# A change to a kernel

A Trainium2 kernel in raw Bass for eight cores. Each change is traced through the code before it is run; then its result is given, and at the end why.

## The inputs

From the reference program:

~~~python
D_MODEL = 1024
BATCH = 1
SEQ = 1024
DEPTH = 1
CHUNK = 64
HEAD_DIM = 64
A_HEADS = 8
A_KV_HEADS = 2
A_GROUP = A_HEADS // A_KV_HEADS
A_WINDOW = 128
A_WINDOW_CHUNKS = A_WINDOW // CHUNK
B_HEADS = 4
Q_BLOCK = 128
C_WIDTH = 512
CONV_WIDTH = 3
D_FF = -(-8 * D_MODEL // (3 * 256)) * 256
A_WIDTH = A_HEADS * HEAD_DIM
B_WIDTH = B_HEADS * 2 * HEAD_DIM
N_BRANCH = 3
SPLIT_SIZES = (A_HEADS * HEAD_DIM, A_KV_HEADS * HEAD_DIM, A_KV_HEADS * HEAD_DIM,
               B_HEADS * 2 * HEAD_DIM, B_HEADS * 2 * HEAD_DIM, B_HEADS * 2 * HEAD_DIM,
               C_WIDTH, C_WIDTH, C_WIDTH)
SPLIT_POINTS = tuple(int(v) for v in np.cumsum(SPLIT_SIZES)[:-1])
IN_WIDTH = sum(SPLIT_SIZES)
ALPHA = (2 * DEPTH) ** 0.25
BETA = (8 * DEPTH) ** -0.25
NEG = -1e30
EPS = 1e-5
kernel_name = 'hybrid_chunk_causal_encoder'
_drawn_inputs = setup_inputs
def setup_inputs(seed: int = 0) -> dict:
    key = jax.random.key(seed)
    ks = jax.random.split(key, 20)
    f32 = jnp.float32
    nrm = lambda k, shape, scale: jax.random.normal(k, shape, f32) * scale
    return {
        'x': nrm(ks[0], (BATCH, SEQ, D_MODEL), 1.0),
        'w_in': nrm(ks[1], (DEPTH, D_MODEL, IN_WIDTH), D_MODEL ** -0.5),
        'sink': nrm(ks[2], (DEPTH, A_HEADS), 0.5),
        'lam_q1': nrm(ks[3], (DEPTH, HEAD_DIM), 0.1),
        'lam_k1': nrm(ks[4], (DEPTH, HEAD_DIM), 0.1),
        'lam_q2': nrm(ks[5], (DEPTH, HEAD_DIM), 0.1),
        'lam_k2': nrm(ks[6], (DEPTH, HEAD_DIM), 0.1),
        'subln_g': 1.0 + nrm(ks[7], (DEPTH, 2 * HEAD_DIM), 0.02),
        'conv_w': nrm(ks[8], (DEPTH, CONV_WIDTH, C_WIDTH), CONV_WIDTH ** -0.5),
        'w_branch': nrm(ks[9], (DEPTH, N_BRANCH, A_WIDTH, D_MODEL), BETA * A_WIDTH ** -0.5),
        'w_gate': nrm(ks[10], (DEPTH, D_MODEL, N_BRANCH * D_MODEL), D_MODEL ** -0.5),
        'b_gate': nrm(ks[11], (DEPTH, N_BRANCH * D_MODEL), 0.01),
        'w_out': nrm(ks[12], (DEPTH, D_MODEL, D_MODEL), BETA * D_MODEL ** -0.5),
        'ln1_g': 1.0 + nrm(ks[13], (DEPTH, D_MODEL), 0.02),
        'ln1_b': nrm(ks[14], (DEPTH, D_MODEL), 0.01),
        'w_ffn_in': nrm(ks[15], (DEPTH, D_MODEL, 2 * D_FF), D_MODEL ** -0.5),
        'w_ffn_down': nrm(ks[16], (DEPTH, D_FF, D_MODEL), BETA * D_FF ** -0.5),
        'ln2_g': 1.0 + nrm(ks[17], (DEPTH, D_MODEL), 0.02),
        'ln2_b': nrm(ks[18], (DEPTH, D_MODEL), 0.01),
    }
def setup_inputs(seed=0):
    import zlib
    import numpy as np
    out = dict(_drawn_inputs(seed))
    spreads = {}
    factors = {'sink': 200.0,
     'lam_q1': 8.0,
     'lam_k1': 8.0,
     'lam_q2': 200.0,
     'lam_k2': 5.06,
     'subln_g': 28.799,
     'b_gate': 8.0,
     'ln1_b': 5.487,
     'ln2_g': 23.878,
     'ln2_b': 48.138}
    for name, (base, spread) in spreads.items():
        noise = np.random.default_rng([zlib.crc32(name.encode()), seed]).standard_normal(out[name].shape)
        drawn = base * np.exp(spread * noise) if base else spread * noise
        out[name] = __import__('jax').numpy.asarray(drawn.astype(out[name].dtype))
    for name, factor in factors.items():
        out[name] = (out[name] * factor).astype(out[name].dtype)
    return out
~~~

## The kernel

This version passes the check below. Parts that the changes do not touch are left out, as marked.

~~~python
import math
import numpy as np
import concourse.bass as bass
from concourse import mybir
from concourse.alu_op_type import AluOpType as ALU
from contextlib import ExitStack
F32 = mybir.dt.float32
F32R = mybir.dt.float32r
BF16 = mybir.dt.bfloat16
ACT = mybir.ActivationFunctionType
CORES = 8
PART = 128
HALF = 512
TOKENS = 1024
OWN = TOKENS // CORES
WIDTH = 1024
KT = WIDTH // PART
CHUNK = 64
CHUNKS = TOKENS // CHUNK
HEAD = 64
A_HEADS = 8
A_GROUP = 4
A_KEYS = 3 * CHUNK
B_HEADS = 4
C_TILES = 4
TAPS = 3
HALO = TAPS - 1
BRANCH_KT = 4
D_FF = 2816
FF_COLS = 256
FF_STEPS = D_FF // FF_COLS
X_PIECES = 4
X_COLS = TOKENS // X_PIECES
FIRST_PIECES = 4
QUARTERS = 4
QUARTER = WIDTH // QUARTERS
PIECES = [range(0, 2), range(2, 3), range(3, 4)]
ALPHA = 2.0 ** 0.25
EPS = 1e-5
LAMBDA_INIT = 0.8 - 0.6 * math.exp(-0.3 * 0)
Q_SCALE = -(HEAD ** -0.5)
RMS_SHIFT = 2.0 ** -20
MASKED = 1e32
COL_QA = 0
COL_KA = A_HEADS * HEAD
COL_QB = COL_KA + 4 * HEAD
COL_KB = COL_QB + HALF
COL_VB = COL_KB + HALF
COL_CB = COL_VB + HALF
COL_CC = COL_CB + HALF
COL_CU = COL_CC + HALF
BLOCK = 2048
RING = 6
SPLIT_BUFFERS = 3
EARLY = 2
MORE = 2
UNITS = [(2, 0), (2, 1), (0, 0), (1, 0), (0, 1), (1, 1)]
class Script:
    def __init__(self):
        self.blocks, self.left, self.split = [], [], []
        self.steps = []
        self.hi_steps, self.lo_steps = 0, 0
        self.hi_buffer, self.hi_before = {}, {}
        self.queue = [(n, None) for n in range(SPLIT_BUFFERS + MORE)]
        self.away = True
        self.write()
        last = len(self.split)
        self.steps = [step for step in self.steps if step[0] not in ("hi", "lo") or step[1] < last]
    def do(self, *steps):
        self.steps += steps
    def his(self, most=RING):
        for _ in range(min(most, len(self.queue))):
            self.hi_buffer[self.hi_steps], self.hi_before[self.hi_steps] = self.queue.pop(0)
            self.steps.append(("hi", self.hi_steps))
            self.hi_steps += 1
    def los(self, most=RING):
        for _ in range(min(most, self.hi_steps - self.lo_steps)):
            self.steps.append(("lo", self.lo_steps))
            self.lo_steps += 1
    def splits(self, most=RING):
        self.his(most)
        self.los()
    def take(self, name, split=True):
        if split:
            self.split.append(len(self.blocks))
        self.blocks.append(name)
    def leave(self, name):
        b = self.blocks.index(name)
        self.left.append(name)
        if b in self.split:
            buffer = self.hi_buffer[self.split.index(b)]
            if buffer < SPLIT_BUFFERS or not self.away:
                self.queue.append((buffer, name))
    def write(self):
        do, take, leave = self.do, self.take, self.leave
        his, los, splits = self.his, self.los, self.splits
        def gate(u, part):
            take(("gate", u, part))
            do(("gate", u, part))
            leave(("gate", u, part))
        def branch(u):
            take(("branch", u))
            do(("branch", u))
            leave(("branch", u))
        def open_gate(u):
            do(("gbias", u), ("sigmoid", u))
        def keys(h, half):
            if h % 2 == half == 0:
                take(("k", h // 2))
            do(("k", h, half))
            if h % 2 == half == 1:
                leave(("k", h // 2))
        def values(part, first, last):
            for j in range(first, last):
                do(("v", part, j))
# ... lines 116 to 135 left out
        for part in range(2):
# ... lines 137 to 146 left out
        for part in range(2):
# ... lines 148 to 255 left out
                    do(("resid", half))
                    if half:
                        do(("resid", 2))
                else:
                    los()
                his(1)
        do(("norm1",), ("x1turn", 0), ("x1turn", 1))
        take(("ffn", 0, 0))
        do(("ffn", 0, 0, 0))
        los(1)
        do(("x1turn", 2), ("x1turn", 3), ("ffn", 0, 0, 1))
        leave(("ffn", 0, 0))
        his(1)
        los(1)
        for i in range(FF_STEPS + 1):
# ... lines 271 to 275 left out
                        leave(("ffn", i, part))
                    if part:
                        do(("act", i))
                    his(1)
                    if i < FF_STEPS - 1 or not part:
                        los(1)
            if i == 0:
                do(("keep",))
            if 1 <= i <= FF_STEPS:
                do(("hturn", i - 1))
            if i == FF_STEPS - 1:
                los(1)
            if 2 <= i < FF_STEPS:
                take(("down", i - 2))
# ... lines 290 to 295 left out
        last = range(FF_STEPS - 2, FF_STEPS)
        for i in last:
            take(("down", i))
        for piece in range(len(PIECES)):
# ... lines 300 to 304 left out
SCRIPT = Script()
BLOCKS = SCRIPT.blocks
AT = {name: n for n, name in enumerate(BLOCKS)}
SPLITS = SCRIPT.split
SPLIT_AT = {n: s for s, n in enumerate(SPLITS)}
RING_GROWS = {AT["branch", 4]: range(RING, RING + EARLY),
# ... lines 311 to 314 left out
    places, before, turns = [], [], []
# ... lines 316 to 320 left out
        n, last = queue.pop(0)
# ... lines 322 to 325 left out
RING_PLACE, RING_BEFORE, RING_TURN = ring_places()
def build_program(nc):
    def given(name, shape):
        return nc.dram_tensor(name, shape, F32, kind="ExternalInput").ap()
# ... lines 330 to 334 left out
    taps = given("taps", [PART, C_TILES, TAPS])
    gate_bias = given("gate_bias", [len(UNITS), HALF])
    lambdas = given("lambdas", [1, 4 * HEAD])
    sink = given("sink", [1, A_HEADS])
    subln_g = given("subln_g", [PART, 1])
    norms = given("norms", [4, WIDTH])
    out = nc.dram_tensor("out", [OWN, WIDTH], F32, kind="ExternalOutput").ap()
    ctx = ExitStack()
    with ctx:
        place = [1152]
        def put(name, shape, dt=F32, at=None):
            size = 2 if dt == BF16 else 4
            for n in shape[1:]:
                size *= n
            at = place if at is None else at
            t = nc.alloc_sbuf_tensor_at(name, shape, dt, offset=at[0])
            at[0] = (at[0] + size + 31) // 32 * 32
            assert at[0] <= 229344, (name, at[0])
            return t
        def over(name, lower, shape, dt=F32):
            return put(name, shape, dt, [lower])
        def sem(name):
            return ctx.enter_context(nc.semaphore(name))
# ... lines 358 to 368 left out
        x_hi = put("x_hi", x_shape, F32R)
# ... lines 370 to 379 left out
        for first, lower, count in ((RING, prob_at, EARLY), (RING + EARLY, values_at, MORE)):
# ... lines 381 to 408 left out
        neg_sink = put("neg_sink", [PART, A_HEADS])
        gain_in = put("gain_in", [PART, 1])
        rms_gain = put("rms_gain", [PART, 1])
        rms_eps = put("rms_eps", [PART, 1])
        ln_eps = put("ln_eps", [PART, 1])
        root_unused = put("root_unused", [PART, 1])
        a_low = put("a_low", [PART, A_HEADS])
        a_den = put("a_den", [PART, A_HEADS])
        a_sink = put("a_sink", [PART, A_HEADS])
        a_sunk = put("a_sunk", [PART, A_HEADS])
        a_inv = put("a_inv", [PART, A_HEADS])
        low = put("low", [PART, B_HEADS, 2])
        den = put("den", [PART, B_HEADS, 2])
# ... lines 422 to 426 left out
        at = [prob_at]
        a_turned = put("a_turned", [PART, A_HEADS, 2, PART], F32, at)
        a_prob = put("a_prob", [PART, A_HEADS, 2 * PART], F32, at)
        at = [prob_at]
# ... lines 431 to 437 left out
        at = [turned_at]
        ka_t = put("ka_t", [PART, A_KEYS], F32, at)
        va_t = put("va_t", [PART, A_KEYS], F32, at)
        a_mix = put("a_mix", [PART, A_HEADS, HEAD], F32, at)
        at = [x_at + piece_size]
        norm_in = put("norm_in", [PART, 4, WIDTH], F32, at)
        yb_hi = put("yb_hi", [PART, BRANCH_KT, PART], F32R, at)
        yb_lo = put("yb_lo", [PART, BRANCH_KT, PART], F32R, at)
        assert at[0] <= x_hi_at
        x_res = over("x_res", bias_at, [PART, WIDTH])
        at = [x_hi_at + piece_size]
        m_hi = put("m_hi", [PART, KT, PART], F32R, at)
        m_lo = put("m_lo", [PART, KT, PART], F32R, at)
        x1 = put("x1", [PART, WIDTH], F32, at)
        x1_hi = put("x1_hi", [PART, KT, PART], F32R, at)
        x1_lo = put("x1_lo", [PART, KT, PART], F32R, at)
        x1_kept = put("x1_kept", [PART, WIDTH], F32, at)
        assert at[0] <= x_end
        at = [turned_at]
# ... lines 457 to 460 left out
        y2 = put("y2", [PART, WIDTH], F32, at)
        stats = [put(f"stats{n}", [PART, QUARTERS, 6], F32, at) for n in range(2)]
        moments = [put(f"moments{n}", [PART, 2], F32, at) for n in range(2)]
        ln_root = [put(f"ln_root{n}", [PART, 1], F32, at) for n in range(2)]
        ln_inv = [put(f"ln_inv{n}", [PART, 1], F32, at) for n in range(2)]
        assert at[0] <= sig_at
        pair = [ctx.enter_context(nc.psum_tensor(f"pair{n}", [PART, WIDTH], F32)) for n in range(4)]
        raw_landed = [sem(f"raw_landed{n}") for n in range(RING + EARLY + MORE)]
        first_landed = [sem(f"first_landed{n}") for n in range(FIRST_PIECES)]
        x_landed = [sem(f"x_landed{n}") for n in range(X_PIECES)]
        hidden_landed = sem("hidden_landed")
        taps_landed = sem("taps_landed")
        small_landed = sem("small_landed")
        bias_landed = [sem(f"bias_landed{n}") for n in range(2)]
        x_res_landed = sem("x_res_landed")
        norm_landed = [sem(f"norm_landed{n}") for n in range(2)]
        out_stored = sem("out_stored")
        made = sem("made")
        block_used = sem("block_used")
        v_summed = sem("v_summed")
# ... lines 481 to 492 left out
        x1_turned = sem("x1_turned")
# ... lines 494 to 515 left out
        rms_rooted = sem("rms_rooted")
        yb_hi_made = sem("yb_hi_made")
        gated = sem("gated")
        m_hi_made = sem("m_hi_made")
        ln_rooted = sem("ln_rooted")
        x1_hi_made = sem("x1_hi_made")
        x1_scaled = sem("x1_scaled")
        silu_made = sem("silu_made")
        h_hi_made = sem("h_hi_made")
        split_lo = sem("split_lo")
        x_lo_made = sem("x_lo_made")
        prepared = sem("prepared")
        biases_made = sem("biases_made")
# ... lines 529 to 548 left out
        residual = sem("residual")
        ln_steps = sem("ln_steps")
        centred = sem("centred")
        normed = sem("normed")
        x1_lo_made = sem("x1_lo_made")
        h_made = sem("h_made")
        h_lo_made = sem("h_lo_made")
        def halves(half):
            return slice(HALF * half, HALF * half + HALF)
        def slot(b):
            return RING_PLACE[b]
        def landed(b):
            return 16 * (RING_TURN[b] - (slot(b) == 0))
        def used(name):
            return SCRIPT.left.index(name) + 1
        def split_parts(s):
            n = BLOCK // (4 if s == 0 else 2)
            return [slice(first, first + n) for first in range(0, BLOCK, n)]
        def parts_split(s, part):
            return sum(len(split_parts(n)) for n in range(s)) + part + 1
        def split_done(name, half):
            s = SPLIT_AT[AT[name]]
            return parts_split(s, (half + 1) * len(split_parts(s)) // 2 - 1)
        def hi_lo(name):
            b = AT[name]
            return w_hi[SCRIPT.hi_buffer[SPLIT_AT[b]]], w_lo[slot(b)]
        gate_sums = pair[1][:, halves(0)]
        def branch_sums(u):
            n, half = ((1, 1), (2, 1), (1, 0), (0, 0), (1, 1), (0, 1))[u]
            return pair[n][:, halves(half)]
        def conv_sums(w, s, c, n_tok):
            if w == s == 0 and c == 1:
                return pair[3][:, 0:n_tok]
            return pair[w][:, HALF * s + 2 * PART * c:HALF * s + 2 * PART * c + n_tok]
        def quarter(q):
            return slice(QUARTER * q, QUARTER * q + QUARTER)
        def piece_columns(piece):
            return slice(QUARTER * PIECES[piece][0], QUARTER * (PIECES[piece][-1] + 1))
        def out_sums(piece):
            return (pair[0][:, halves(0)], pair[0][:, HALF:HALF + QUARTER], pair[1][:, HALF:HALF + QUARTER])[piece]
        def down_sums(piece):
            return (pair[3][:, halves(0)], pair[3][:, HALF:HALF + QUARTER], pair[0][:, 0:QUARTER])[piece]
        def map_rows(m):
            return slice(HEAD * m, HEAD * m + HEAD)
        def qb_sums(g):
            return (pair[2][:, halves(1)], pair[3][:, halves(0)])[g]
        def x1_sums(q):
            return pair[2 + q // 2][:, HALF * (q % 2):HALF * (q % 2) + QUARTER]
        def value_sums(part, j):
            return pair[(3, 0)[part]][:, HALF * (j % 2):HALF * (j % 2) + 2 * PART]
        def f32(ap):
            return ap.bitcast(F32)
        def a_place(n):
            t, v = divmod(n, 2)
            col = HALF * (t // 2) + A_KEYS * (t % 2)
            return pair[2 + v][:, col:col + A_KEYS]
        def a_head(n):
            t, v = divmod(n, 2)
            return A_GROUP * v + t
        block = ctx.enter_context(nc.Block())
        @block.sync
        def _(sp):
            def load_block(b):
                if RING_BEFORE[b] is not None:
                    sp.wait_ge(block_used, used(RING_BEFORE[b]))
                elif RING <= slot(b) < RING + EARLY:
                    sp.wait_ge(b_turned, 6 + 2 * (slot(b) - RING))
                elif b >= RING:
                    sp.wait_ge(b_valued, B_HEADS)
                sp.dma_start(raw[slot(b)][:, :], weights[b]).then_inc(raw_landed[slot(b)], 16)
            def load_x(p):
                sp.dma_start(x_raw[:, p, :, :], x_all[p]).then_inc(x_landed[p], 16)
            def load_norm(n):
                for row in (2 * n, 2 * n + 1):
                    sp.dma_start(norm_in[:, row, :], norms[row:row + 1, :].partition_broadcast(PART))\
                      .then_inc(norm_landed[n], 16)
            for n in range(FIRST_PIECES):
                kts = slice(KT // FIRST_PIECES * n, KT // FIRST_PIECES * (n + 1))
                cols = slice(BLOCK // FIRST_PIECES * n, BLOCK // FIRST_PIECES * (n + 1))
                sp.dma_start(xc[:, kts, :], x_conv[:, kts, :]).then_inc(first_landed[n], 16)
                sp.dma_start(raw[0][:, cols], weights[0][:, cols]).then_inc(first_landed[n], 16)
            for b in range(len(BLOCKS)):
                if b:
                    load_block(b)
                if b == AT["cu", 1]:
                    load_x(0)
                elif b == AT["v", 0]:
                    load_x(1)
                    load_x(2)
                elif b == AT["v", 0] + 1:
                    load_x(3)
                elif b == AT["v", 0] + 2:
                    sp.dma_start(lam_in[:, :, :].rearrange("p a b -> p (a b)"), lambdas.partition_broadcast(PART))\
                      .then_inc(small_landed, 16)
                    sp.dma_start(sink_in[:, :], sink.partition_broadcast(PART)).then_inc(small_landed, 16)
                    sp.dma_start(gain_in[:, :], subln_g).then_inc(small_landed, 16)
                elif b == AT["branch", 5]:
                    sp.wait_ge(b_logits, 2 * B_HEADS)
                    sp.dma_start(x_res[:, :], x_own).then_inc(x_res_landed, 16)
                elif b == AT["out", 0, 0]:
                    sp.wait_ge(v_summed, KT - 1 + 4)
                    load_norm(0)
            load_norm(1)
            for half in range(2):
                sp.wait_ge(normed, QUARTERS + half + 1)
                sp.dma_start(out[:, halves(half)], y2[:, halves(half)]).then_inc(out_stored, 16)
            sp.wait_ge(out_stored, 32)
        @block.gpsimd
        def _(pool):
            pool.iota(bias_b[:, 0:OWN], pattern=[[-1, OWN]], base=0, channel_multiplier=1,
                      allow_small_or_imprecise_dtypes=True).then_inc(made, 1)
            pool.iota(bias_b[:, OWN:TOKENS], pattern=[[CHUNK, CHUNKS - 2], [-1, CHUNK]], base=CHUNK, channel_multiplier=1,
                      allow_small_or_imprecise_dtypes=True).then_inc(made, 1)
            pool.memset(ident[:, :], 0.0).then_inc(made, 1)
            pool.wait_ge(made, 3)
            pool.affine_select(out=ident[:, :], in_=ident[:, :], compare_op=ALU.not_equal, fill=1.0, base=0,
                               pattern=[[-1, PART]], channel_multiplier=1).then_inc(made, 1)
            pool.memset(rms_eps[:, :], EPS * RMS_SHIFT).then_inc(made, 1)
            pool.memset(ln_eps[:, :], EPS).then_inc(made, 1)
            pool.memset(va[:, 1, :], 0.0).then_inc(made, 1)
            pool.wait_ge(x_landed[X_PIECES - 1], 16)
            for u in range(len(UNITS)):
                if u >= 2:
                    pool.wait_ge(gate_biased, u - 1)
                pool.dma_start(unit_bias[u % 2][:, :], gate_bias[u:u + 1, :].partition_broadcast(PART))\
                    .then_inc(bias_landed[u % 2], 16)
        MADE = 7
        @block.scalar
        def _(act):
            act.dma_start(taps_in[:, :, :], taps).then_inc(taps_landed, 16)
            act.dma_start(hidden_in[:, :], hidden.partition_broadcast(PART)).then_inc(hidden_landed, 16)
            for step in SCRIPT.steps:
                k, a = step[0], step[1:]
                if k == "hi":
# ... lines 683 to 690 left out
                    for cols in split_parts(s):
                        act.activation(hi[:, cols], raw[slot(b)][:, cols], ACT.Copy).then_inc(split_hi, 1)
                elif k == "x":
                    p, = a
                    act.wait_ge(x_landed[p], 16)
                    for kts in (slice(0, KT // 2), slice(KT // 2, KT)):
                        act.activation(x_hi[:, p, kts, :], x_raw[:, p, kts, :], ACT.Copy).then_inc(x_hi_made, 1)
                elif k == "conv":
                    w, s = a
# ... lines 700 to 798 left out
                elif k == "bvalue":
                    h, = a
                    act.wait_ge(b_valued, h + 1)
                    act.activation(mixed[:, h, :], pair[1][:, HALF:HALF + PART], ACT.Copy, scale=inv[:, h, 0:1]).then_inc(b_mixed, 1)
                    act.activation(squares[:, :], pair[1][:, HALF:HALF + PART], ACT.Square, scale=inv[:, h, 0:1],
                                   accum_out=square_sum[:, h:h + 1]).then_inc(b_squared, 1)
# ... lines 805 to 807 left out
                elif k == "rms":
                    act.wait_ge(b_squared, B_HEADS)
                    act.activation(rms_root[:, :], square_sum[:, :], ACT.Sqrt, scale=RMS_SHIFT / PART,
                                   bias=rms_eps[:, 0:1]).then_inc(rms_rooted, 1)
                elif k == "ybturn":
                    act.wait_ge(yb_turned, 1)
                    act.activation(yb_hi[:, :, :].rearrange("p t c -> p (t c)"), pair[3][:, HALF:WIDTH], ACT.Copy,
                                   scale=rms_gain[:, 0:1]).then_inc(yb_hi_made, 1)
                elif k == "sigmoid":
                    u, = a
                    act.wait_ge(gate_biased, u + 1)
                    act.activation(sig[u % 3][:, :], sig[u % 3][:, :], ACT.Sigmoid).then_inc(gated, 1)
                elif k == "mturn":
                    g, = a
                    act.wait_ge(m_turned, g + 1)
                    act.activation(m_hi[:, 4 * g:4 * g + 4, :].rearrange("p k c -> p (k c)"), pair[2][:, halves(g)],
                                   ACT.Copy).then_inc(m_hi_made, 1)
                elif k in ("norm1", "norm2"):
                    n = int(k == "norm2")
                    act.wait_ge(ln_steps, 2 * n + 1)
                    act.activation(ln_root[n][:, :], moments[n][:, 1:2], ACT.Sqrt, bias=ln_eps[:, 0:1])\
                       .then_inc(ln_rooted, 1)
                elif k == "x1turn":
                    q, = a
                    act.wait_ge(x1_turned, q + 1)
                    act.activation(x1_hi[:, 2 * q:2 * q + 2, :].rearrange("p k c -> p (k c)"), x1_sums(q), ACT.Copy)\
                       .then_inc(x1_hi_made, 1)
                elif k == "keep":
                    act.wait_ge(normed, QUARTERS)
                    act.activation(x1_kept[:, :], x1[:, :], ACT.Copy, scale=ALPHA).then_inc(x1_scaled, 1)
                elif k == "act":
                    i, = a
                    act.wait_ge(block_used, used(("ffn", i, 1)))
                    if i >= 2:
                        act.wait_ge(h_made, i - 1)
                    act.activation(silu[i % 2][:, :], pair[1][:, HALF * (i % 2):HALF * (i % 2) + FF_COLS], ACT.Silu)\
                       .then_inc(silu_made, 1)
                elif k == "hturn":
# ... lines 846 to 849 left out
                    act.activation(h_hi[i % 3][:, :, :].rearrange("p k c -> p (k c)"),
                                   pair[2][:, HALF * (i % 2):HALF * (i % 2) + FF_COLS], ACT.Copy).then_inc(h_hi_made, 1)
        @block.vector
        def _(dve):
            def flat(t):
                return t.rearrange("p k c -> p (k c)")
            dve.wait_ge(made, 2)
            dve.scalar_tensor_tensor(out=bias_b[:, 0:OWN], in0=bias_b[:, 0:OWN], scalar=-1.0, in1=bias_b[:, 0:OWN],
                                     op0=ALU.mult, op1=ALU.max).then_inc(biases_made, 1)
            dve.wait_ge(hidden_landed, 16)
            dve.tensor_tensor(bias_b[:, OWN:TOKENS].rearrange("p (m c) -> p m c", c=CHUNK),
                              bias_b[:, OWN:TOKENS].rearrange("p (m c) -> p m c", c=CHUNK),
                              hidden_in[:, 2:CHUNKS].rearrange("p (m o) -> p m o", o=1)
                              .to_broadcast([PART, CHUNKS - 2, CHUNK]), ALU.add).then_inc(biases_made, 1)
            dve.wait_ge(biases_made, 2)
            dve.memset(bias_b[0:CHUNK, CHUNK:OWN], MASKED).then_inc(biases_made, 1)
            BIASES = 4 + A_HEADS
            PREPARED = 6
            PIECE_STEPS = [sum(1 + len(quarters) for quarters in PIECES[:n]) for n in range(len(PIECES) + 1)]
            def piece_statistics(n, y, piece):
                dve.wait_ge(residual, PIECE_STEPS[-1] * n + PIECE_STEPS[piece] + 1)
                for q in PIECES[piece]:
                    dve.bn_stats(stats[n][:, q, :], y[:, quarter(q)]).then_inc(residual, 1)
            def layer_norm(n, y, parts, after=None):
                dve.wait_ge(residual, PIECE_STEPS[-1] * (n + 1))
                gain, shift = norm_in[:, 2 * n, :], norm_in[:, 2 * n + 1, :]
                dve.bn_aggr(moments[n][:, :], stats[n][:, :, :].rearrange("p a b -> p (a b)")).then_inc(ln_steps, 1)
                dve.wait_ge(norm_landed[n], 32)
                dve.wait_ge(ln_steps, 2 * n + 1)
                for q in range(parts):
                    cols = slice(WIDTH // parts * q, WIDTH // parts * (q + 1))
                    dve.scalar_tensor_tensor(out=y[:, cols], in0=y[:, cols], scalar=moments[n][:, 0:1], in1=gain[:, cols],
                                             op0=ALU.subtract, op1=ALU.mult).then_inc(centred, 1)
                    if q == 0:
                        dve.wait_ge(ln_rooted, n + 1)
                        dve.reciprocal(ln_inv[n][:, :], ln_root[n][:, :]).then_inc(ln_steps, 1)
                        dve.wait_ge(ln_steps, 2 * n + 2)
                    dve.wait_ge(centred, QUARTERS * n + q + 1)
                    dve.scalar_tensor_tensor(out=y[:, cols], in0=y[:, cols], scalar=ln_inv[n][:, 0:1], in1=shift[:, cols],
                                             op0=ALU.mult, op1=ALU.add).then_inc(normed, 1)
                    if after and q in (1, 2):
                        after(q - 1)
            def x1_low(q):
                dve.wait_ge(x1_hi_made, q + 1)
                dve.tensor_tensor(flat(x1_lo[:, 2 * q:2 * q + 2, :]), x1_sums(q), f32(flat(x1_hi[:, 2 * q:2 * q + 2, :])),
                                  ALU.subtract).then_inc(x1_lo_made, 1)
            for step in SCRIPT.steps:
                k, a = step[0], step[1:]
                if k == "lo":
                    s, = a
                    b = SPLITS[s]
                    hi = w_hi[SCRIPT.hi_buffer[s]]
                    for part, cols in enumerate(split_parts(s)):
                        dve.wait_ge(split_hi, parts_split(s, part))
                        dve.tensor_tensor(w_lo[slot(b)][:, cols], raw[slot(b)][:, cols], f32(hi[:, cols]), ALU.subtract)\
                           .then_inc(split_lo, 1)
                elif k == "x":
                    p, = a
# ... lines 908 to 911 left out
                elif k == "conv":
                    w, s = a
                    tiles = slice(2 * s, 2 * s + 2)
                    if w == 1:
                        dve.wait_ge(block_used, used(("cu", s)))
                        dve.wait_ge(cc_copied, 2 * s + 2)
                        dve.tensor_tensor(z[:, tiles, :],
                                          pair[1][:, halves(s)].rearrange("p (c t) -> p c t", c=2)[:, :, 0:HALO + OWN],
                                          cc_kept[:, tiles, :], ALU.mult).then_inc(z_made, 1)
                        dve.wait_ge(z_made, s + 1)
                        dve.wait_ge(taps_landed, 16)
# ... lines 923 to 1055 left out
                elif k == "merge":
# ... lines 1057 to 1060 left out
                    if u < 2:
                        dve.tensor_tensor(part, branch_sums(u), sig[u % 3][:, :], ALU.mult).then_inc(half_merged, 1)
                    else:
                        dve.tensor_tensor(sig[u % 3][:, :], branch_sums(u), sig[u % 3][:, :], ALU.mult)\
                           .then_inc(branch_gated, 1)
                        dve.wait_ge(branch_gated, u - 1)
                        dve.tensor_tensor(part, part, sig[u % 3][:, :], ALU.add).then_inc(half_merged, 1)
                elif k == "mturn":
                    g, = a
                    dve.wait_ge(m_hi_made, g + 1)
                    dve.tensor_tensor(flat(m_lo[:, 4 * g:4 * g + 4, :]), pair[2][:, halves(g)],
                                      f32(flat(m_hi[:, 4 * g:4 * g + 4, :])), ALU.subtract).then_inc(m_lo_made, 1)
                elif k == "resid":
                    piece, = a
# ... lines 1075 to 1078 left out
                    else:
                        dve.wait_ge(block_used, used(("out", 1, piece // 2)))
                    dve.scalar_tensor_tensor(out=x1[:, cols], in0=x_res[:, cols], scalar=ALPHA, in1=out_sums(piece),
                                             op0=ALU.mult, op1=ALU.add).then_inc(residual, 1)
                    piece_statistics(0, x1, piece)
                elif k == "norm1":
                    layer_norm(0, x1, QUARTERS, x1_low)
                elif k == "x1turn" and a[0] >= 2:
                    x1_low(a[0])
                elif k == "act":
                    i, = a
                    dve.wait_ge(silu_made, i + 1)
                    if i >= 2:
                        dve.wait_ge(h_turned, i - 1)
                    dve.tensor_tensor(h_tok[i % 2][:, :], pair[1][:, HALF * (i % 2) + FF_COLS:HALF * (i % 2) + 2 * FF_COLS],
                                      silu[i % 2][:, :], ALU.mult).then_inc(h_made, 1)
                elif k == "hturn":
                    i, = a
                    dve.wait_ge(h_hi_made, i + 1)
                    dve.tensor_tensor(flat(h_lo[i % 3][:, :, :]), pair[2][:, HALF * (i % 2):HALF * (i % 2) + FF_COLS],
                                      f32(flat(h_hi[i % 3][:, :, :])), ALU.subtract).then_inc(h_lo_made, 1)
                elif k == "norm2":
                    dve.wait_ge(x1_scaled, 1)
                    for piece in range(len(PIECES)):
                        cols = piece_columns(piece)
                        dve.wait_ge(down_summed, piece + 1)
                        dve.tensor_tensor(y2[:, cols], x1_kept[:, cols], down_sums(piece), ALU.add).then_inc(residual, 1)
                        piece_statistics(1, y2, piece)
                    layer_norm(1, y2, 2)
        @block.tensor
        def _(pe):
            def three(sums, stat_hi, stat_lo, mov_hi, mov_lo, first, last):
                pe.matmul(sums, stat_hi, mov_hi, start=first, stop=False)
                pe.matmul(sums, stat_hi, mov_lo, start=False, stop=False)
                return pe.matmul(sums, stat_lo, mov_hi, start=False, stop=last)
            def own_rows(name, sums, hi, lo, kts, first, last, numbers=range(4),
                         pairs_made=None, cols=slice(0, HALF)):
                w_high, w_low = hi_lo(name)
                for n in numbers:
                    kt = kts[n]
                    if n % 2 == 0:
                        pe.wait_ge(split_lo, split_done(name, n // 2))
                        if pairs_made is not None:
                            pe.wait_ge(pairs_made, kt // 2 + 1)
                    mov = slice(HALF * n + cols.start, HALF * n + cols.stop)
                    ins = three(sums, hi[:, kt, 0:OWN], lo[:, kt, 0:OWN], w_high[:, mov], w_low[:, mov], first and n == 0,
                                last and n == len(kts) - 1)
                return ins
            def turn(sums, tiles):
                for n, tile in enumerate(tiles):
                    ins = pe.transpose(sums[:, PART * n:PART * n + PART], tile, ident[:, :])
                return ins
            for step in SCRIPT.steps:
                k, a = step[0], step[1:]
                if k == "conv":
# ... lines 1134 to 1142 left out
                    for c, kt in products:
                        if b == c == 0 and kt % (KT // FIRST_PIECES) == 0:
                            pe.wait_ge(first_landed[kt // (KT // FIRST_PIECES)], 32)
                        col = 2 * PART * kt + PART * c
                        ins = pe.matmul(conv_sums(w, s, c, n_tok), raw[slot(b)][:, col:col + PART], xc[:, kt, tokens],
                                        start=kt == 0, stop=kt == KT - 1)
                    ins.then_inc(block_used, 1)
                elif k == "v":
                    part, j = a
# ... lines 1152 to 1308 left out
                elif k == "branch":
# ... lines 1310 to 1322 left out
                    else:
                        pe.wait_ge(v_copied, 2 * KT)
                    own_rows(("branch", u), branch_sums(u), hi, lo, range(BRANCH_KT), True, True).then_inc(block_used, 1)
                elif k == "mturn":
                    g, = a
# ... lines 1328 to 1331 left out
                elif k == "out":
# ... lines 1333 to 1335 left out
                    for piece in (1, 2) if half else (0,):
                        first = piece_columns(piece).start - HALF * half
                        ins = own_rows(("out", kh, half), out_sums(piece), m_hi, m_lo, range(4 * kh, 4 * kh + 4), kh == 0,
                                       kh == 1, cols=slice(first, first + QUARTER * len(PIECES[piece])))
                        if kh == piece == 1:
                            ins.then_inc(out_summed, 1)
                    ins.then_inc(block_used, 1)
                elif k == "x1turn":
                    q, = a
                    pe.wait_ge(normed, q + 1)
                    pe.wait_ge(m_lo_made, 2)
                    pe.wait_ge(yb_lo_made, 1)
                    turn(x1_sums(q), [x1[:, PART * j:PART * j + PART] for j in range(2 * q, 2 * q + 2)]).then_inc(x1_turned, 1)
                elif k == "ffn":
                    i, s = a[0:2]
                    if i == 0:
                        pe.wait_ge(half_merged, len(UNITS))
                    elif i >= 2:
                        pe.wait_ge(h_made, i - 1)
                    for part in a[2:] or range(2):
                        ins = own_rows(("ffn", i, s), pair[1][:, halves(i % 2)], x1_hi, x1_lo, range(4 * s, 4 * s + 4),
                                       s == 0, s == 1, (2 * part, 2 * part + 1), x1_lo_made if i == 0 else None)
                    if part:
                        ins.then_inc(block_used, 1)
                elif k == "hturn":
                    i, = a
                    pe.wait_ge(h_made, i + 1)
                    if i < 2:
                        pe.wait_ge(x1_lo_made, QUARTERS)
                    else:
                        pe.wait_ge(h_lo_made, i - 1)
                    turn(pair[2][:, HALF * (i % 2):HALF * (i % 2) + FF_COLS],
                         [h_tok[i % 2][:, PART * n:PART * n + PART] for n in range(2)]).then_inc(h_turned, 1)
                elif k == "down":
# ... lines 1370 to 1372 left out
                    pe.wait_ge(h_lo_made, i + 1)
                    pe.wait_ge(split_lo, split_done(name, 1))
                    for piece in pieces:
                        for n in range(2):
# ... lines 1377 to 1379 left out
                        if i == FF_STEPS - 1:
                            ins.then_inc(down_summed, 1)
                    if i < FF_STEPS - 1 and piece == len(PIECES) - 1:
                        ins.then_inc(block_used, 1)
def tall(w, cols):
    return w[:, cols].reshape(KT, PART, -1).transpose(1, 0, 2).reshape(PART, BLOCK)
def wide(w, rows, cols):
    return w[rows, cols].reshape(4, PART, HALF).transpose(1, 0, 2).reshape(PART, BLOCK)
# ... lines 1388 to 1421 left out
def kernel(x, w_in, sink, lam_q1, lam_k1, lam_q2, lam_k2, subln_g, conv_w, w_branch, w_gate, b_gate, w_out, ln1_g, ln1_b,
# ... lines 1423 to 1427 left out
    every = {
        "weights": lay_out_weights(*(np.asarray(w)[0] for w in (w_in, w_branch, w_gate, w_out, w_ffn_in, w_ffn_down))),
        "taps": f(np.asarray(conv_w)[0].reshape(TAPS, C_TILES, PART).transpose(2, 1, 0)),
        "gate_bias": f(np.stack([np.asarray(b_gate)[0].reshape(3, 2, HALF)[n, half] for n, half in UNITS])),
        "lambdas": f(np.concatenate([np.asarray(v) for v in (lam_q1, lam_k1, lam_q2, lam_k2)], axis=1)),
        "sink": f(np.asarray(sink)),
        "subln_g": f(np.asarray(subln_g)[0].reshape(PART, 1)),
        "norms": f(np.concatenate([np.asarray(v) for v in (ln1_g, ln1_b, ln2_g, ln2_b)])),
    }
    by_chunk = tokens.reshape(CHUNKS, CHUNK, WIDTH)
    in_maps = []
    for c in range(CORES):
        order = [2 * c, 2 * c + 1] + [(2 * c - n) % CHUNKS for n in range(1, CHUNKS - 1)]
        mine = by_chunk[order].reshape(X_PIECES, X_COLS, KT, PART).transpose(0, 3, 2, 1)
        own = tokens[OWN * c:OWN * c + OWN]
        before = tokens[OWN * c - HALO:OWN * c] if c else np.zeros((HALO, WIDTH), np.float32)
# ... lines 1444 to 1452 left out
~~~

## The check

Each version is built for the chip and then run in the instruction-level simulator with its race detector on. The run must end, and the outputs must be finite and agree with the reference within bounds. A version can fail by a data race, a semaphore race, a deadlock, NaN or inf, wrong values, a read of memory that it has not written, or a refusal by the build. The simulator fills memory that was never written with NaN and refuses most reads of bytes that still belong to an earlier tile. The race detector takes semaphore waits and drains, with what follows from them, as order. Queue order serves between TensorE's matmuls and transposes, except in the row-tile case below; on another engine it does not order a compute instruction's write after an earlier compute instruction's read, whatever the distance. It also counts as data races, when nothing orders them, two engines on one PSUM bank and 32-partition quadrant, reads included; two matmuls from different row tiles of one tiling mode into one bank and quadrant; and two Pool instructions in which different Q7 cores both read or both write the same 16 partitions, the cores being counted from each operand's start partition. A wait on an engine's compute instruction covers its earlier compute instructions. Most reads of SBUF or PSUM bytes last written under another tensor's name are refused, padding included.

## Change 1, to the kernel above

~~~diff
--- before.py
+++ after.py
@@ -29,6 +29,7 @@
 D_FF = 2816
 FF_COLS = 256
 FF_STEPS = D_FF // FF_COLS
+KEEP_BUSY = 7
 X_PIECES = 4
 X_COLS = TOKENS // X_PIECES
 FIRST_PIECES = 4
@@ -259,7 +260,7 @@
                 else:
                     los()
                 his(1)
-        do(("norm1",), ("x1turn", 0), ("x1turn", 1))
+        do(("busy",), ("norm1",), ("x1turn", 0), ("x1turn", 1))
         take(("ffn", 0, 0))
         do(("ffn", 0, 0, 0))
         los(1)
@@ -279,8 +280,6 @@
                     his(1)
                     if i < FF_STEPS - 1 or not part:
                         los(1)
-            if i == 0:
-                do(("keep",))
             if 1 <= i <= FF_STEPS:
                 do(("hturn", i - 1))
             if i == FF_STEPS - 1:
@@ -338,6 +337,7 @@
     sink = given("sink", [1, A_HEADS])
     subln_g = given("subln_g", [PART, 1])
     norms = given("norms", [4, WIDTH])
+    norm_columns = given("norm_columns", [PART, 2, KT])
     out = nc.dram_tensor("out", [OWN, WIDTH], F32, kind="ExternalOutput").ap()
     ctx = ExitStack()
     with ctx:
@@ -412,6 +412,7 @@
         rms_eps = put("rms_eps", [PART, 1])
         ln_eps = put("ln_eps", [PART, 1])
         root_unused = put("root_unused", [PART, 1])
+        columns_in = put("columns_in", [PART, 2, KT])
         a_low = put("a_low", [PART, A_HEADS])
         a_den = put("a_den", [PART, A_HEADS])
         a_sink = put("a_sink", [PART, A_HEADS])
@@ -443,6 +444,7 @@
         norm_in = put("norm_in", [PART, 4, WIDTH], F32, at)
         yb_hi = put("yb_hi", [PART, BRANCH_KT, PART], F32R, at)
         yb_lo = put("yb_lo", [PART, BRANCH_KT, PART], F32R, at)
+        x1_t = put("x1_t", [PART, KT, PART], F32, at)
         assert at[0] <= x_hi_at
         x_res = over("x_res", bias_at, [PART, WIDTH])
         at = [x_hi_at + piece_size]
@@ -471,6 +473,7 @@
         hidden_landed = sem("hidden_landed")
         taps_landed = sem("taps_landed")
         small_landed = sem("small_landed")
+        columns_landed = sem("columns_landed")
         bias_landed = [sem(f"bias_landed{n}") for n in range(2)]
         x_res_landed = sem("x_res_landed")
         norm_landed = [sem(f"norm_landed{n}") for n in range(2)]
@@ -519,7 +522,9 @@
         m_hi_made = sem("m_hi_made")
         ln_rooted = sem("ln_rooted")
         x1_hi_made = sem("x1_hi_made")
-        x1_scaled = sem("x1_scaled")
+        x1_t_made = sem("x1_t_made")
+        x1_gained = sem("x1_gained")
+        x1_shifted = sem("x1_shifted")
         silu_made = sem("silu_made")
         h_hi_made = sem("h_hi_made")
         split_lo = sem("split_lo")
@@ -642,6 +647,7 @@
                       .then_inc(small_landed, 16)
                     sp.dma_start(sink_in[:, :], sink.partition_broadcast(PART)).then_inc(small_landed, 16)
                     sp.dma_start(gain_in[:, :], subln_g).then_inc(small_landed, 16)
+                    sp.dma_start(columns_in[:, :, :], norm_columns).then_inc(columns_landed, 16)
                 elif b == AT["branch", 5]:
                     sp.wait_ge(b_logits, 2 * B_HEADS)
                     sp.dma_start(x_res[:, :], x_own).then_inc(x_res_landed, 16)
@@ -672,6 +678,11 @@
                     pool.wait_ge(gate_biased, u - 1)
                 pool.dma_start(unit_bias[u % 2][:, :], gate_bias[u:u + 1, :].partition_broadcast(PART))\
                     .then_inc(bias_landed[u % 2], 16)
+            pool.wait_ge(norm_landed[0], 32)
+            pool.wait_ge(normed, QUARTERS)
+            pool.tensor_tensor(x1_kept[:, :], x1[:, :], norm_in[:, 0, :], ALU.mult).then_inc(x1_gained, 1)
+            pool.wait_ge(x1_gained, 1)
+            pool.tensor_tensor(x1_kept[:, :], x1_kept[:, :], norm_in[:, 1, :], ALU.add).then_inc(x1_shifted, 1)
         MADE = 7
         @block.scalar
         def _(act):
@@ -829,12 +840,13 @@
                        .then_inc(ln_rooted, 1)
                 elif k == "x1turn":
                     q, = a
+                    act.wait_ge(columns_landed, 16)
                     act.wait_ge(x1_turned, q + 1)
-                    act.activation(x1_hi[:, 2 * q:2 * q + 2, :].rearrange("p k c -> p (k c)"), x1_sums(q), ACT.Copy)\
-                       .then_inc(x1_hi_made, 1)
-                elif k == "keep":
-                    act.wait_ge(normed, QUARTERS)
-                    act.activation(x1_kept[:, :], x1[:, :], ACT.Copy, scale=ALPHA).then_inc(x1_scaled, 1)
+                    for n in range(2):
+                        kt = 2 * q + n
+                        act.activation(x1_hi[:, kt, :], x1_sums(q)[:, PART * n:PART * n + PART], ACT.Identity,
+                                       scale=columns_in[:, 0, kt:kt + 1], bias=columns_in[:, 1, kt:kt + 1])\
+                           .then_inc(x1_hi_made, 1)
                 elif k == "act":
                     i, = a
                     act.wait_ge(block_used, used(("ffn", i, 1)))
@@ -870,29 +882,43 @@
                 dve.wait_ge(residual, PIECE_STEPS[-1] * n + PIECE_STEPS[piece] + 1)
                 for q in PIECES[piece]:
                     dve.bn_stats(stats[n][:, q, :], y[:, quarter(q)]).then_inc(residual, 1)
-            def layer_norm(n, y, parts, after=None):
+            def moments_made(n):
                 dve.wait_ge(residual, PIECE_STEPS[-1] * (n + 1))
-                gain, shift = norm_in[:, 2 * n, :], norm_in[:, 2 * n + 1, :]
                 dve.bn_aggr(moments[n][:, :], stats[n][:, :, :].rearrange("p a b -> p (a b)")).then_inc(ln_steps, 1)
-                dve.wait_ge(norm_landed[n], 32)
-                dve.wait_ge(ln_steps, 2 * n + 1)
-                for q in range(parts):
-                    cols = slice(WIDTH // parts * q, WIDTH // parts * (q + 1))
-                    dve.scalar_tensor_tensor(out=y[:, cols], in0=y[:, cols], scalar=moments[n][:, 0:1], in1=gain[:, cols],
-                                             op0=ALU.subtract, op1=ALU.mult).then_inc(centred, 1)
-                    if q == 0:
-                        dve.wait_ge(ln_rooted, n + 1)
-                        dve.reciprocal(ln_inv[n][:, :], ln_root[n][:, :]).then_inc(ln_steps, 1)
-                        dve.wait_ge(ln_steps, 2 * n + 2)
-                    dve.wait_ge(centred, QUARTERS * n + q + 1)
-                    dve.scalar_tensor_tensor(out=y[:, cols], in0=y[:, cols], scalar=ln_inv[n][:, 0:1], in1=shift[:, cols],
-                                             op0=ALU.mult, op1=ALU.add).then_inc(normed, 1)
-                    if after and q in (1, 2):
-                        after(q - 1)
+            def root_inverted(n):
+                dve.wait_ge(ln_rooted, n + 1)
+                dve.reciprocal(ln_inv[n][:, :], ln_root[n][:, :]).then_inc(ln_steps, 1)
+                dve.wait_ge(ln_steps, 2 * n + 2)
+            def first_norm():
+                moments_made(0)
+                root_inverted(0)
+                for q in range(QUARTERS):
+                    dve.tensor_scalar(x1[:, quarter(q)], x1[:, quarter(q)], moments[0][:, 0:1], ln_inv[0][:, 0:1],
+                                      ALU.subtract, ALU.mult).then_inc(normed, 1)
             def x1_low(q):
-                dve.wait_ge(x1_hi_made, q + 1)
-                dve.tensor_tensor(flat(x1_lo[:, 2 * q:2 * q + 2, :]), x1_sums(q), f32(flat(x1_hi[:, 2 * q:2 * q + 2, :])),
-                                  ALU.subtract).then_inc(x1_lo_made, 1)
+                dve.wait_ge(columns_landed, 16)
+                dve.wait_ge(x1_turned, q + 1)
+                for n in range(2):
+                    kt = 2 * q + n
+                    dve.tensor_scalar(x1_t[:, kt, :], x1_sums(q)[:, PART * n:PART * n + PART], columns_in[:, 0, kt:kt + 1],
+                                      columns_in[:, 1, kt:kt + 1], ALU.mult, ALU.add).then_inc(x1_t_made, 1)
+                dve.wait_ge(x1_t_made, 2 * q + 2)
+                dve.wait_ge(x1_hi_made, 2 * q + 2)
+                dve.tensor_tensor(flat(x1_lo[:, 2 * q:2 * q + 2, :]), flat(x1_t[:, 2 * q:2 * q + 2, :]),
+                                  f32(flat(x1_hi[:, 2 * q:2 * q + 2, :])), ALU.subtract).then_inc(x1_lo_made, 1)
+            def second_norm():
+                moments_made(1)
+                dve.wait_ge(norm_landed[1], 32)
+                dve.wait_ge(ln_steps, 3)
+                for half in range(2):
+                    cols = halves(half)
+                    dve.scalar_tensor_tensor(out=y2[:, cols], in0=y2[:, cols], scalar=moments[1][:, 0:1],
+                                             in1=norm_in[:, 2, cols], op0=ALU.subtract, op1=ALU.mult).then_inc(centred, 1)
+                    if half == 0:
+                        root_inverted(1)
+                    dve.wait_ge(centred, half + 1)
+                    dve.scalar_tensor_tensor(out=y2[:, cols], in0=y2[:, cols], scalar=ln_inv[1][:, 0:1],
+                                             in1=norm_in[:, 3, cols], op0=ALU.mult, op1=ALU.add).then_inc(normed, 1)
             for step in SCRIPT.steps:
                 k, a = step[0], step[1:]
                 if k == "lo":
@@ -1082,8 +1108,8 @@
                                              op0=ALU.mult, op1=ALU.add).then_inc(residual, 1)
                     piece_statistics(0, x1, piece)
                 elif k == "norm1":
-                    layer_norm(0, x1, QUARTERS, x1_low)
-                elif k == "x1turn" and a[0] >= 2:
+                    first_norm()
+                elif k == "x1turn":
                     x1_low(a[0])
                 elif k == "act":
                     i, = a
@@ -1098,28 +1124,43 @@
                     dve.tensor_tensor(flat(h_lo[i % 3][:, :, :]), pair[2][:, HALF * (i % 2):HALF * (i % 2) + FF_COLS],
                                       f32(flat(h_hi[i % 3][:, :, :])), ALU.subtract).then_inc(h_lo_made, 1)
                 elif k == "norm2":
-                    dve.wait_ge(x1_scaled, 1)
+                    dve.wait_ge(x1_shifted, 1)
                     for piece in range(len(PIECES)):
                         cols = piece_columns(piece)
                         dve.wait_ge(down_summed, piece + 1)
-                        dve.tensor_tensor(y2[:, cols], x1_kept[:, cols], down_sums(piece), ALU.add).then_inc(residual, 1)
+                        dve.scalar_tensor_tensor(out=y2[:, cols], in0=x1_kept[:, cols], scalar=ALPHA,
+                                                 in1=down_sums(piece), op0=ALU.mult, op1=ALU.add).then_inc(residual, 1)
                         piece_statistics(1, y2, piece)
-                    layer_norm(1, y2, 2)
+                    second_norm()
         @block.tensor
         def _(pe):
             def three(sums, stat_hi, stat_lo, mov_hi, mov_lo, first, last):
                 pe.matmul(sums, stat_hi, mov_hi, start=first, stop=False)
                 pe.matmul(sums, stat_hi, mov_lo, start=False, stop=False)
                 return pe.matmul(sums, stat_lo, mov_hi, start=False, stop=last)
-            def own_rows(name, sums, hi, lo, kts, first, last, numbers=range(4),
-                         pairs_made=None, cols=slice(0, HALF)):
+            def first_rows(s, part):
+                name = ("ffn", 0, s)
+                w_high, w_low = hi_lo(name)
+                pe.wait_ge(split_lo, split_done(name, part))
+                q = 2 * s + part
+                for n in range(2):
+                    kt = 2 * q + n
+                    mov = halves(2 * part + n)
+                    pe.wait_ge(x1_hi_made, kt + 1)
+                    pe.matmul(pair[1][:, halves(0)], x1_hi[:, kt, :], w_high[:, mov], start=kt == 0, stop=False)
+                    pe.matmul(pair[1][:, halves(0)], x1_hi[:, kt, :], w_low[:, mov], start=False, stop=False)
+                pe.wait_ge(x1_lo_made, q + 1)
+                for n in range(2):
+                    kt = 2 * q + n
+                    ins = pe.matmul(pair[1][:, halves(0)], x1_lo[:, kt, :], w_high[:, halves(2 * part + n)], start=False,
+                                    stop=kt == KT - 1)
+                return ins
+            def own_rows(name, sums, hi, lo, kts, first, last, numbers=range(4), cols=slice(0, HALF)):
                 w_high, w_low = hi_lo(name)
                 for n in numbers:
                     kt = kts[n]
                     if n % 2 == 0:
                         pe.wait_ge(split_lo, split_done(name, n // 2))
-                        if pairs_made is not None:
-                            pe.wait_ge(pairs_made, kt // 2 + 1)
                     mov = slice(HALF * n + cols.start, HALF * n + cols.stop)
                     ins = three(sums, hi[:, kt, 0:OWN], lo[:, kt, 0:OWN], w_high[:, mov], w_low[:, mov], first and n == 0,
                                 last and n == len(kts) - 1)
@@ -1340,6 +1381,10 @@
                         if kh == piece == 1:
                             ins.then_inc(out_summed, 1)
                     ins.then_inc(block_used, 1)
+                elif k == "busy":
+                    pe.wait_ge(residual, 1)
+                    for n in range(KEEP_BUSY):
+                        pe.matmul(pair[0][:, halves(0)], x_hi[:, 0, 0, 0:OWN], x_hi[:, 0, 0:2, :], start=True, stop=True)
                 elif k == "x1turn":
                     q, = a
                     pe.wait_ge(normed, q + 1)
@@ -1353,8 +1398,11 @@
                     elif i >= 2:
                         pe.wait_ge(h_made, i - 1)
                     for part in a[2:] or range(2):
-                        ins = own_rows(("ffn", i, s), pair[1][:, halves(i % 2)], x1_hi, x1_lo, range(4 * s, 4 * s + 4),
-                                       s == 0, s == 1, (2 * part, 2 * part + 1), x1_lo_made if i == 0 else None)
+                        if i == 0:
+                            ins = first_rows(s, part)
+                        else:
+                            ins = own_rows(("ffn", i, s), pair[1][:, halves(i % 2)], x1_hi, x1_lo, range(4 * s, 4 * s + 4),
+                                           s == 0, s == 1, (2 * part, 2 * part + 1))
                     if part:
                         ins.then_inc(block_used, 1)
                 elif k == "hturn":
@@ -1432,6 +1480,7 @@
         "lambdas": f(np.concatenate([np.asarray(v) for v in (lam_q1, lam_k1, lam_q2, lam_k2)], axis=1)),
         "sink": f(np.asarray(sink)),
         "subln_g": f(np.asarray(subln_g)[0].reshape(PART, 1)),
+        "norm_columns": f(np.stack([np.asarray(v).reshape(KT, PART).T for v in (ln1_g, ln1_b)], axis=1)),
         "norms": f(np.concatenate([np.asarray(v) for v in (ln1_g, ln1_b, ln2_g, ln2_b)])),
     }
     by_chunk = tokens.reshape(CHUNKS, CHUNK, WIDTH)
~~~

### Trace

1. The diff, hunk by hunk.
 - `KEEP_BUSY = 7` is a constant. The script puts `("busy",)` before `("norm1",)` and drops `("keep",)`.
 - New DRAM input `norm_columns` [128, 2, 8], SBUF `columns_in` and semaphore `columns_landed`, with one SP DMA.
 - New SBUF `x1_t` [128, 8, 128] F32 after `yb_lo`.
 - `x1_scaled` goes; `x1_t_made`, `x1_gained` and `x1_shifted` come.
 - Pool gets two `tensor_tensor` instructions on `x1`, `norm_in`, `x1_kept`.
 - ACT `x1turn` becomes two Identity activations per q, with scale and bias from `columns_in`.
 - DVE `layer_norm` splits into `first_norm` and `second_norm`; `x1_low` now reads `x1_sums(q)` into `x1_t`. `norm2` applies ALPHA.
 - PE gets `first_rows` and `busy`; `own_rows` loses `pairs_made`.
 - The host adds `norm_columns`.

2. The `busy` step. It waits `residual` >= 1, then runs seven matmuls into `pair[0][:, halves(0)]`. `residual` reaches 1 when DVE finishes the `resid` of piece 0, whose `out_sums(0)` is that same bank. Pieces 1 and 2 read `pair[0][:, HALF:...]` and `pair[1][:, HALF:...]`, which are other banks. The next user of the bank is `down_sums(2)`, written by PE itself and read by DVE after `down_summed`. Does the operand still hold `x_hi`? `m_hi` begins at `x_hi_at + piece_size`, so piece 0 stays under its own name. The moving operand is 2 x 256 = 512 columns, one bank; how the builder treats its three-dim shape against a two-dim output is not shown. The bank is free when `residual` reaches 1.

3. Space for `x1_t`. From `x_at + piece_size`: `norm_in` 16384 bytes, `yb_hi` 2048, `yb_lo` 2048, `x1_t` 8*128*4 = 4096, sum 24576. One x piece is 8*256*4 = 8192, and three are 24576. If `x_hi` directly follows four raw pieces, the assert holds with equality. The lines that place `x_raw` are left out, so the equality rests on that layout.

4. First norm counts. `moments_made(0)` waits `residual` for all pieces, and `bn_aggr` takes `ln_steps` to 1. ACT waits 1, roots, and raises `ln_rooted` to 1. DVE reciprocal takes `ln_steps` to 2, and DVE waits 2. Four `tensor_scalar` instructions take `normed` to 4. The second norm runs `ln_steps` 3 and 4, `centred` 1 and 2 (the first norm no longer increments it), and `normed` 5 and 6. SP waits `QUARTERS + half + 1`, which is 5 and 6. All counts agree.

5. Pool. It waits `norm_landed[0]` >= 32 (two DMAs of 16) and `normed` >= 4, so `x1` and the gain and shift rows are there. The earlier occupants of `x1_kept` are ordered as for the removed `keep`, which also waited `normed` 4. The second instruction waits `x1_gained`. All operands are in SBUF and start at partition 0. `norm2` waits `x1_shifted` 1, after both. Value: (xhat*g + b)*ALPHA + sums, as before.

6. ACT `x1turn`, q = 0. The waits are `columns_landed` 16 and `x1_turned` >= 1. Two activations read `pair[2][:, 0:128]` and `[:, 128:256]`, the first bank of `pair[2]`, and raise `x1_hi_made` to 1 and 2. The scale and bias are [128, 1] F32 columns, landed before use. Column kt of `norm_columns` holds `v[kt*128 + p]` at partition p, matching the transposed tile. For q = 3 the tiles are 6 and 7 in `pair[3]`'s second bank, and the count is 8.

7. DVE `x1_low`, q = 0. The old code waited `dve.wait_ge(x1_hi_made, q + 1)` before touching `x1_sums(q)`. The new code waits
 `dve.wait_ge(x1_turned, q + 1)`
 and then issues two `tensor_scalar` instructions that read `x1_sums(q)`. Is there order against ACT's activations on the same bank? ACT waits exactly the same `x1_turned` >= 1. The wait `dve.wait_ge(x1_hi_made, 2 * q + 2)` comes after both DVE reads, so it orders only the subtraction. In the other direction, ACT waits nothing that DVE's `x1_t` reads increment: `x1_t_made` is waited only by DVE.

8. Could an earlier wait order them indirectly? The script is `("norm1",), ("x1turn", 0), ("x1turn", 1)`. DVE goes from `first_norm` straight to `x1_low(0)`; its last wait on ACT is `ln_rooted` 1, which precedes ACT's `x1turn` 0. ACT goes from the `norm1` root to `x1turn` 0 with only `columns_landed` and `x1_turned`. Both engines are released by the same PE transpose. So ACT's read of tile 0 and DVE's read of tile 0 have no path between them in either direction. The operands cover all 128 partitions, so every quadrant coincides.

9. Are two reads enough? The Trainium skill's PSUM page states that ScalarE and VectorE on one bank and quadrant collide, reads against reads included, with an error and wrong data. The check counts the same pair as a data race. For q = 1, 2 and 3 the same pair recurs on the other three banks.

10. PE `first_rows`. For s = 0, part 0: `x1_hi_made` 1 then 2, `x1_lo_made` 1. For s = 1, part 1: 7, 8 and 4. Start is at kt 0, stop at kt 7 on the last lo product. No wait is out of reach: DVE raises `x1_lo_made` per `x1turn`, and `first_rows` for q = 1 runs in `("ffn", 0, 0, 1)` after that step. `hturn` 0 writes `pair[2]` only after `x1_lo_made` 4, which covers both engines' reads. No cycle appears.

11. Weighing. The counts, the Pool arithmetic, the busy bank and the values close; the `x1_t` space closes if the raw pieces lie next to `x_hi`. The unordered ACT and DVE reads of each `x1_sums` bank remain, and they are unordered on every schedule. The forecast is a data race reported at the first `x1turn`, as a PSUM bank conflict.

Verdict before the run: it fails with a data race (chance of passing: 4 in 100).

### Result

The version failed with a data race.

~~~text
PsumBankConflict: PSUM bank conflict (core 0): Activation READ(pair2) and the earlier DVE READ(pair2) both use PSUM bank 4, partitions 0-31, and nothing orders them: the earlier instruction is DVE instruction #223 and engine Activation is only synchronized with DVE instructions through #218.
Prior Instruction I-1342 : DVE TensorScalarPtr out=[dt.float32@x1_t_146_set+128:[[1024, 128], [1, 128]]] in=[dt.float32@pair2_set+128:[[1024, 128], [1, 128]], dt.float32@columns_in_119_set+1:[[16, 128], [1, 1]], dt.float32@columns_in_119_set+9:[[16, 128], [1, 1]]] op0=AluOpType.mult reverse0=False op1=AluOpType.add reverse1=False apply_transpose=False is_tensor_scalar_addr=False is_scalar_tensor_tensor=False is_tensor_tensor_scan=False negate_second_output=False  update:S[x1_t_made]++1
Current Instruction I-720 : ACT Activation wait:S[x1_turned]>=1 out=[dt.float32r@x1_hi_151_set:[[1024, 128], [1, 128]]] in=[dt.float32@pair2_set:[[1024, 128], [1, 128]], dt.float32@columns_in_119_set+8:[[16, 128], [1, 1]], dt.float32@columns_in_119_set:[[16, 128], [1, 1]], 0] func=ActivationFunctionType.Identity  update:S[x1_hi_made]++1
~~~

## Trying a fix

Step 7 found it: DVE #223 is `x1_low(0)`'s second read of `pair2`, bank 4, while ACT is ordered only through #218, the first `normed` increment. The repair moves the `x1_hi_made` wait ahead of both DVE reads; `x1_low` serves every q, so all four banks are covered.

~~~diff
--- before.py
+++ after.py
@@ -898,5 +898,5 @@
             def x1_low(q):
                 dve.wait_ge(columns_landed, 16)
-                dve.wait_ge(x1_turned, q + 1)
+                dve.wait_ge(x1_hi_made, 2 * q + 2)
                 for n in range(2):
                     kt = 2 * q + n
@@ -904,5 +904,4 @@
                                       columns_in[:, 1, kt:kt + 1], ALU.mult, ALU.add).then_inc(x1_t_made, 1)
                 dve.wait_ge(x1_t_made, 2 * q + 2)
-                dve.wait_ge(x1_hi_made, 2 * q + 2)
                 dve.tensor_tensor(flat(x1_lo[:, 2 * q:2 * q + 2, :]), flat(x1_t[:, 2 * q:2 * q + 2, :]),
                                   f32(flat(x1_hi[:, 2 * q:2 * q + 2, :])), ALU.subtract).then_inc(x1_lo_made, 1)
~~~

ACT's two activations for q raise `x1_hi_made` to 2q + 2 after waiting for the transpose, so DVE's reads follow both ACT and PE. For each q, ACT's two activations wait for nothing from `x1_low(q)`, so no cycle arises, and the count matches the old later wait. `hturn` still waits for `x1_lo_made` 4. The remaining risk is a hidden fault later, in the Pool pair on `x1_kept` or in bytes under `x1_t`; both look ordered. Chance of passing: 88 in 100.

The patched version passed the check.

The pass confirms that `x1_low`, ordered behind ACT's two activations for each q, leaves no conflict the check reports; the patched version was not run on a chip. The Pool pair and `x1_t` also passed. The patch cures the fault. It gives up the overlap of DVE's `x1_t` instructions with ACT's activations, which one bank forbids anyway. ACT could instead wait for `x1_t_made`, with DVE reading first.

## Why change 1 failed

Two engines may not be on one PSUM bank and 32-partition quadrant without order, reads included; the check states this, and so does the Trainium skill's PSUM page. Before the change, `x1_low` began with `dve.wait_ge(x1_hi_made, q + 1)`, so DVE read the bank only after ACT's single activation. On a chip such reads collide where they overlap in time: colliding readers mostly get wrong data, usually with status 1004.

The trace in hindsight. The forecast was right. Steps 7 and 8 decided it, and step 9 supplied the rule that reads collide with reads. The message shows the conflict for q = 0; for q = 1 to 3 it follows from the same code but was not reported. Step 3 rested on the left-out placement of `x_raw`, and step 2 left open the three-dim moving operand. The program was built and ran, so the space assert held and the builder took the operand; the patched version keeps both lines and passed. No second fault showed.

To carry over. When a change lets a second engine read a PSUM bank directly, check that semaphores order its accesses against the first engine's in the same 32-partition quadrants, whichever engine goes first. A wait on the TensorE producer that releases both does not order them, even if both only read and their columns differ.
